# A change to a kernel

A Trainium2 kernel in Tile for eight cores. Each change is traced through the code before it is run; then its result is given, and at the end why.

## The inputs

From the reference program:

~~~python
D_MODEL = 2048
BATCH = 1
SEQ = 512
DEPTH = 1
CHUNK = 64
N_META = 16
FRONT_PAD = CHUNK - N_META
Q_BLOCK = 128
EPS = 1e-6
RET_WIDTH = D_MODEL // 2
RET_DV = 128
RET_HEADS = RET_WIDTH // RET_DV
RET_DK = 128
RET_QK = RET_HEADS * RET_DK
DIFF_WIDTH = D_MODEL // 2
DIFF_DH = 64
DIFF_DV = 2 * DIFF_DH
DIFF_HEADS = DIFF_WIDTH // DIFF_DV
DIFF_QK = DIFF_HEADS * 2 * DIFF_DH
MIX_WIDTH = RET_WIDTH + DIFF_WIDTH
IN_SIZES = [RET_QK, RET_QK, RET_WIDTH, RET_WIDTH, DIFF_QK, DIFF_QK, DIFF_WIDTH, DIFF_WIDTH]
IN_WIDTH = sum(IN_SIZES)
kernel_name = 'hymba_retention_diffattn_chunk_causal'
_drawn_inputs = setup_float32
def setup_float32(seed: int = 0) -> dict:
    key = jax.random.key(0)
    ks = jax.random.split(key, 13)
    f32 = jnp.float32
    return {
        'x': jax.random.normal(ks[0], (BATCH, SEQ, D_MODEL), f32),
        'meta_tokens': jax.random.normal(ks[1], (N_META, D_MODEL), f32),
        'norm_g': 1.0 + 0.01 * jax.random.normal(ks[2], (DEPTH, D_MODEL), f32),
        'w_in': jax.random.normal(ks[3], (DEPTH, D_MODEL, IN_WIDTH), f32) * D_MODEL ** -0.5,
        'w_out': jax.random.normal(ks[4], (DEPTH, MIX_WIDTH, D_MODEL), f32) * MIX_WIDTH ** -0.5,
        'ret_norm_g': 1.0 + 0.01 * jax.random.normal(ks[5], (DEPTH, RET_WIDTH), f32),
        'diff_norm_g': 1.0 + 0.01 * jax.random.normal(ks[6], (DEPTH, DIFF_WIDTH), f32),
        'lambda_q1': 0.1 * jax.random.normal(ks[7], (DEPTH, DIFF_DH), f32),
        'lambda_k1': 0.1 * jax.random.normal(ks[8], (DEPTH, DIFF_DH), f32),
        'lambda_q2': 0.1 * jax.random.normal(ks[9], (DEPTH, DIFF_DH), f32),
        'lambda_k2': 0.1 * jax.random.normal(ks[10], (DEPTH, DIFF_DH), f32),
        'final_norm_g': 1.0 + 0.01 * jax.random.normal(ks[11], (D_MODEL,), f32),
    }
def setup_float32(seed=0):
    import zlib
    import numpy as np
    out = dict(_drawn_inputs(seed))
    spreads = {}
    factors = {'norm_g': 5.747,
     'ret_norm_g': 55.812,
     'diff_norm_g': 64.0,
     'lambda_q1': 26.864,
     'lambda_k1': 41.952,
     'lambda_q2': 28.925,
     'lambda_k2': 43.862,
     'final_norm_g': 33.7}
    for name, (base, spread) in spreads.items():
        noise = np.random.default_rng([zlib.crc32(name.encode()), seed]).standard_normal(out[name].shape)
        drawn = base * np.exp(spread * noise) if base else spread * noise
        out[name] = __import__('jax').numpy.asarray(drawn.astype(out[name].dtype))
    for name, factor in factors.items():
        out[name] = (out[name] * factor).astype(out[name].dtype)
    return out
def setup_inputs():
    return {k: jnp.asarray(v).astype(jnp.bfloat16) for k, v in setup_float32(0).items()}
~~~

## The kernel

This version passes the check below.

~~~python
import numpy as np
import ml_dtypes
import concourse.bass as bass
from concourse import mybir
BF = mybir.dt.bfloat16
U16 = mybir.dt.uint16
F32 = mybir.dt.float32
ACT = mybir.ActivationFunctionType
ALU = mybir.AluOpType
AX = mybir.AxisListType
D = 2048
KT = 16
NM = 16
EPS = 1e-6
LAM_INIT = 0.8 - 0.6 * float(np.exp(-0.3 * 0))
NEG = -1e30
OCLIP = 2.0**66
OVER = 2.0**108
LMAX = 88.7
LAMCLIP = 2.0**115
def input_shard_spec():
    return {
        "x": (None, ("core_a", "core_b", "hbm"), None),
        "w_out": (None, None, ("core_a", "core_b", "hbm")),
        "ret_norm_g": (None, ("core_a", "core_b", "hbm")),
        "diff_norm_g": (None, ("core_a", "core_b", "hbm")),
        "final_norm_g": (("core_a", "core_b", "hbm"),),
    }
def _tables():
    bf = ml_dtypes.bfloat16
    p = np.arange(128)
    tab = np.zeros((8, 128, 1152), np.float32)
    lin = np.zeros((8, 2, 528), np.float32)
    pos = 48 + np.arange(528)
    for h in range(8):
        s8 = 2.0 ** (2 - h)
        t, s = p[:, None], p[None, :]
        c = np.where(s > t, -2.0 * s8 * (s - t), 0.0)
        c = np.where((t < 64) & (s >= 64), NEG, c)
        tab[h, :, :128] = c
        lg = np.log(np.float32(1.0 - 2.0 ** (-5.0 - h)))
        s, tt = p[:, None], np.arange(512)[None, :]
        dec = np.exp(lg * np.abs(tt - s)) * 128.0**-0.5
        dec = np.where((s >= 64) & (tt < 64), 0.0, dec)
        tab[h, :, 128:640] = dec
        tab[h, :NM, 640:] = np.exp(lg * ((64 + np.arange(512))[None, :] - (48 + np.arange(NM))[:, None])) * 128.0**-0.5
        lin[h, 0] = s8 * 64 * (pos // 64)
        lin[h, 1] = s8 * (pos % 64)
    return tab.astype(bf), lin.astype(bf)
def kernel(tc, ins, outs):
    nc = tc.nc
    out = outs[0]
    x, w_in, w_out = ins["x"], ins["w_in"], ins["w_out"]
    tab_np, lin_np = _tables()
    tab_d = nc.inline_tensor(tab_np, name="tab_const")
    lin_d = nc.inline_tensor(lin_np, name="lin_const")
    def after(inst, other, why):
        tc.add_manual_dep(inst.ins, other.ins.name, mybir.DependencyInfo(mybir.DependencyClass.Sync, mybir.DependencyReason.DATA), reason=why)
    with (
        tc.sbuf_pool(name="const", bufs=1) as cp,
        tc.sbuf_pool(name="work", bufs=3) as wk,
        tc.psum_pool(name="ptr", bufs=2) as ptr,
        tc.psum_pool(name="ppp", bufs=3) as ppp,
        tc.psum_pool(name="pat", bufs=3) as pat,
        tc.manual_schedule(),
    ):
        def psT(shape, nm, dt=BF):
            return ptr.tile(shape, dt, name=nm, tag="tr")
        def psP(shape, nm):
            return ppp.tile(shape, F32, name=nm, tag="pp")
        def psA(shape, nm):
            return pat.tile(shape, F32, name=nm, tag="at")
        xl = cp.tile([80, D], BF, name="xl")
        gv = cp.tile([18, 128], BF, name="gv")
        ws = {g: cp.tile([128, KT, 128], BF, name=f"w_{g}") for g in ("rq", "rk", "dq", "dk")}
        wv = cp.tile([128, KT, 256], BF, name="wv")
        wg = cp.tile([128, KT, 256], BF, name="wg")
        wo = cp.tile([128, KT, 256], BF, name="wo")
        tab = cp.tile([128, 1024], BF, name="tab")
        tabc = cp.tile([128, 128], BF, name="tabc")
        xa = cp.tile([64, 8, 256], BF, name="xa")
        xs = cp.tile([128, 4, 256], BF, name="xs")
        gfin = cp.tile([128, 256], BF, name="gfin")
        lqk = cp.tile([1, 4, 64], BF, name="lqk")
        qd0 = cp.tile([128, 512], BF, name="qd0")
        qd1 = cp.tile([128, 512], BF, name="qd1")
        kd0 = cp.tile([128, 528], BF, name="kd0")
        kd1 = cp.tile([128, 528], BF, name="kd1")
        xq = [cp.tile([128, 4, 528], BF, name=f"xq{q}") for q in range(4)]
        mineq = [cp.tile([128, 4, 64], BF, name=f"mineq{q}") for q in range(4)]
        rbc = cp.tile([128, 528], F32, name="rbc")
        rsend = cp.tile([128, 64], F32, name="rsend")
        ev = [cp.tile([128, 8, 2, 128], BF, name=f"ev{i}") for i in range(4)]
        mine = [cp.tile([128, 2, 128], BF, name=f"mine{i}") for i in range(4)]
        fin = [cp.tile([128, 8, 260 if i == 3 else 258], U16, name=f"fin{i}") for i in range(4)]
        pay = [cp.tile([128, 260 if i == 3 else 258], U16, name=f"pay{i}") for i in range(4)]
        def wload(dst, sec, k0=0, k1=KT):
            src = w_in[0, k0 * 128:k1 * 128, bass.ds(pid * 128 + sec * 1024, 128)].rearrange("(k p) c -> p k c", p=128)
            return nc.sync.dma_start(out=dst, in_=src)
        pid = nc.sync.partition_id()
        nc.scalar.dma_start(out=xl[0:64, :], in_=x[0, :, :])
        nc.scalar.dma_start(out=gv[0:16, :], in_=ins["norm_g"][0, :].rearrange("(k p) -> k p", p=128))
        nc.scalar.dma_start(out=xl[64:80, :], in_=ins["meta_tokens"][:, :])
        wload(ws["dq"][:], 4)
        wload(ws["dk"][:, 0:4, :], 5, 0, 4)
        nc.scalar.preload_act_table(ACT.Exp)
        idf = cp.tile([128, 128], F32, name="idf")
        idb = cp.tile([128, 128], BF, name="idb")
        onesf = cp.tile([128, 128], F32, name="onesf")
        oneb = cp.tile([1, 1], BF, name="oneb")
        mhalf = cp.tile([128, 2], F32, name="mhalf")
        vmT = cp.tile([128, 2, 128], BF, name="vmT")
        nc.gpsimd.memset(idf[:], 0.0)
        nc.gpsimd.affine_select(out=idf[:], in_=idf[:], compare_op=ALU.not_equal, fill=1.0, base=0, pattern=[[-1, 128]], channel_multiplier=1)
        nc.vector.memset(mhalf[:], -0.5)
        nc.vector.tensor_copy(out=idb[:], in_=idf[:])
        nc.vector.memset(onesf[:], 1.0)
        nc.vector.memset(oneb[:], 1.0)
        nc.vector.memset(qd0[64:128, :], 1.0)
        nc.vector.memset(kd1[0:64, :], 0.0)
        nc.vector.memset(qd1[0:64, :], 0.0)
        nc.vector.memset(qd1[0:2, :], 1.0)
        groups = [list(range(8))]
        with tc.collective(replica_groups=groups, shared_outs=[t[:] for t in xq + ev + fin + [rbc, xa]], sems=14) as cc:
            for j, nm in enumerate(("lambda_q1", "lambda_k1", "lambda_q2", "lambda_k2")):
                nc.gpsimd.dma_start(out=lqk[:, j, :], in_=ins[nm][:, :])
            gT = cp.tile([128, 18], F32, name="gT")
            ssq = cp.tile([80, 1], F32, name="ssq")
            rs = cp.tile([80, 1], F32, name="rs")
            junk = cp.tile([80, D], BF, name="junk")
            dgx = cp.tile([80, 80], F32, name="dgx")
            pg = psT([128, 16], "pg")
            nc.tensor.transpose(pg[:], gv[0:16, :], idb[0:16, 0:16])
            nc.vector.tensor_copy(out=gT[:, 0:16], in_=pg[:])
            nc.scalar.activation(out=junk[0:64, :], in_=xl[0:64, :], func=ACT.Square, accum_out=ssq[0:64, :])
            nc.scalar.activation(out=junk[64:80, :], in_=xl[64:80, :], func=ACT.Square, accum_out=ssq[64:80, :])
            evq = []
            for q in range(4):
                if q % 2 == 0:
                    pt = psT([128, 8, 64], "pt")
                o = 4 * (q % 2)
                for kk in range(4):
                    k = 4 * q + kk
                    nc.tensor.transpose(pt[:, o + kk, :], xl[0:64, k * 128:(k + 1) * 128], idb[0:64, 0:64])
                gb = gT[:, 4 * q:4 * q + 4].unsqueeze(2).to_broadcast([128, 4, 64])
                evq.append(nc.vector.tensor_tensor(out=mineq[q][:], in0=pt[:, o:o + 4, :], in1=gb, op=ALU.mult))
            def send_x(q):
                inc = cc.remote_dma_broadcast_einops(xq[q][:, :, 16:528], mineq[q][:], remote_sem=cc.sems[q], repeat="R p k t -> S p k (R t)")
                cc.wait_inc(cc.sems[q], inc, acquire=[xq[q][:, :, 16:528]])
            send_x(0)
            send_x(1)
            def stats(p0, p1, dst):
                n = p1 - p0
                nc.gpsimd.tensor_scalar(out=rs[p0:p1, :], in0=ssq[p0:p1, :], scalar1=1.0 / D, scalar2=EPS, op0=ALU.mult, op1=ALU.add)
                nc.gpsimd.tensor_tensor(out=rs[p0:p1, :], in0=rs[p0:p1, :], in1=mhalf[p0:p1, 0:1], op=ALU.pow)
                dgi = nc.vector.tensor_scalar(out=dgx[p0:p1, 0:n], in0=idf[p0:p1, p0:p1], scalar1=rs[p0:p1, :], scalar2=None, op0=ALU.mult)
                pr = psA([128, 80], "pr")
                nc.tensor.matmul(pr[:, 0:n], lhsT=onesf[p0:p1, :], rhs=dgx[p0:p1, 0:n], start=True, stop=True)
                nc.vector.tensor_copy(out=dst, in_=pr[:, 0:n])
                return dgi
            dgi = stats(0, 64, rsend[:])
            stats(64, 80, rbc[:, 0:16])
            send_x(2)
            send_x(3)
            inc = cc.remote_dma_broadcast_einops(rbc[:, 16:528], rsend[:], remote_sem=cc.sems[4], repeat="R p t -> S p (R t)")
            cc.wait_inc(cc.sems[4], inc, acquire=[rbc[:, 16:528]])
            nc.gpsimd.memset(vmT[:], 0.0)
            ptm = psT([128, 16, 16], "ptm")
            for k in range(KT):
                nc.tensor.transpose(ptm[:, k, :], xl[64:80, k * 128:(k + 1) * 128], idb[64:80, 64:80])
            for q in range(4):
                gm = gT[:, 4 * q:4 * q + 4].unsqueeze(2).to_broadcast([128, 4, 16])
                nc.vector.tensor_tensor(out=xq[q][:, :, 0:16], in0=ptm[:, 4 * q:4 * q + 4, :], in1=gm, op=ALU.mult)
            rhl = cp.tile([1, 2, 528], BF, name="rhl")
            nc.gpsimd.tensor_copy(out=rhl[:, 0, :], in_=rbc[0:1, :])
            nc.gpsimd.tensor_tensor(out=rhl[:, 1, :], in0=rbc[0:1, :], in1=rhl[:, 0, :], op=ALU.subtract)
            after(wload(ws["dk"][:, 4:8, :], 5, 4, 8), evq[0], "between the x quarters")
            after(wload(ws["dk"][:, 8:16, :], 5, 8, 16), evq[1], "between the x quarters")
            after(wload(ws["rk"][:, 0:8, :], 1, 0, 8), dgi, "behind the x exchange")
            nc.sync.dma_start(out=kd0[64:66, :], in_=lin_d[bass.ds(pid, 1), :, :].rearrange("o p f -> (o p) f"))
            nc.sync.dma_start(out=kd1[0:2, :], in_=lin_d[bass.ds(pid, 1), :, :].rearrange("o p f -> (o p) f"))
            nc.sync.dma_start(out=tabc[:], in_=tab_d[bass.ds(pid, 1), :, 0:128].rearrange("o p f -> (o p) f"))
            wload(ws["rk"][:, 8:16, :], 1, 8, 16)
            wload(ws["rq"][:], 0)
            wload(wv[:, :, 0:128], 2)
            wload(wv[:, :, 128:256], 6)
            nc.sync.dma_start(out=tab[:], in_=tab_d[bass.ds(pid, 1), :, 128:1152].rearrange("o p f -> (o p) f"))
            nc.sync.dma_start(out=gv[16:17, :], in_=ins["ret_norm_g"][:, :])
            nc.sync.dma_start(out=gv[17:18, :], in_=ins["diff_norm_g"][:, :])
            wload(wg[:, :, 0:128], 3)
            wload(wg[:, :, 128:256], 7)
            nc.sync.dma_start(out=wo[:], in_=w_out[0].rearrange("(k p) c -> p k c", p=128))
            nc.sync.dma_start(out=gfin[:], in_=ins["final_norm_g"].rearrange("(o c) -> o c", o=1).to_broadcast([128, 256]))
            rqT = cp.tile([128, 512], BF, name="rqT")
            rkT = cp.tile([128, 528], BF, name="rkT")
            def xcol(k, a, n):
                return xq[k // 4][:, k % 4, a:a + n]
            QSPAN = ((16, 256), (272, 256))
            KSPAN = ((0, 272), (272, 256))
            def proj_T(ps, w, span, k0, k1):
                a, n = span
                for k in range(k0, k1):
                    nc.tensor.matmul(ps[:, 0:n], lhsT=w[:, k, :], rhs=xcol(k, a, n), start=k == 0, stop=k == KT - 1)
            def evac(dst, ps, p0, p1, span, c0):
                a, n = span
                nc.vector.tensor_tensor(out=dst[p0:p1, c0:c0 + n], in0=ps[p0:p1, 0:n], in1=rbc[p0:p1, a:a + n], op=ALU.mult)
            acc = [psP([128, 512], "pj") for _ in range(3)] + [psA([128, 512], "pj")]
            plan = [("dq", QSPAN[0]), ("dk", KSPAN[0]), ("dk", KSPAN[1]), ("dq", QSPAN[1])]
            order = {0: (0, 3, 1, 2), 1: (0, 3, 1, 2), 2: (0, 3, 1, 2), 3: (0, 1, 2, 3)}
            for q in range(4):
                for m in order[q]:
                    proj_T(acc[m], ws[plan[m][0]], plan[m][1], 4 * q, 4 * q + 4)
            AT = {}
            ST = {}
            nlam = cp.tile([128, 1], F32, name="nlam")
            def scores(i, c):
                nk = 16 + 128 * (i + 1)
                pieces = [(0, nk)] if nk <= 512 else [(0, 272), (272, nk)]
                npc = len(pieces)
                if c == 0:
                    l = wk.tile([128, 2, 2], F32, name="l", tag="l", bufs=4)
                    ST[i] = (l, [], npc)
                l, P, _ = ST[i]
                q, k, kp = (qd0, kd0, 66) if c == 0 else (qd1, kd1, 128)
                mx = wk.tile([128, 2], F32, name="mx", tag="mx", bufs=4)
                bias = wk.tile([128, 1], F32, name="bias", tag="bias", bufs=4)
                Pt = wk.tile([128, 528], BF, name=f"P{c}", tag=f"P{c}", bufs=3)
                pss = []
                for j, (a, b) in enumerate(pieces):
                    ps = psA([128, 512], "sc")
                    last = b == nk
                    nc.tensor.matmul(ps[:, 0:b - a], lhsT=q[0:kp, 128 * i:128 * i + 128], rhs=k[0:kp, a:b], start=True, stop=not last)
                    if last:
                        nc.tensor.matmul(ps[:, b - a - 128:b - a], lhsT=idb[:], rhs=tabc[:], start=False, stop=True)
                    nc.vector.tensor_reduce(out=mx[:, j:j + 1], in_=ps[:, 0:b - a], axis=AX.X, op=ALU.max)
                    pss.append(ps)
                if npc == 2:
                    nc.vector.tensor_scalar(out=bias[:], in0=mx[:, 0:1], scalar1=mx[:, 1:2], scalar2=-0.125, op0=ALU.max, op1=ALU.mult)
                else:
                    nc.vector.tensor_scalar(out=bias[:], in0=mx[:, 0:1], scalar1=-0.125, scalar2=None, op0=ALU.mult)
                for j, (a, b) in enumerate(pieces):
                    nc.scalar.activation(out=Pt[:, a:b], in_=pss[j][:, 0:b - a], func=ACT.Exp, scale=0.125, bias=bias[:], accum_out=l[:, c, j:j + 1])
                P.append(Pt)
            DG = {}
            def weights(i):
                l, P, npc = ST[i]
                r = wk.tile([128, 2], F32, name="r", tag="r", bufs=4)
                if npc == 2:
                    nc.vector.tensor_tensor(out=r[:], in0=l[:, :, 0], in1=l[:, :, 1], op=ALU.add)
                    nc.vector.reciprocal(out=r[:], in_=r[:])
                else:
                    nc.vector.reciprocal(out=r[:], in_=l[:, :, 0])
                dg0 = wk.tile([128, 128], BF, name="dg0", tag="dg0", bufs=2)
                dg1 = wk.tile([128, 128], BF, name="dg1", tag="dg1", bufs=2)
                nc.vector.tensor_scalar(out=dg0[:], in0=idb[:], scalar1=r[:, 0:1], scalar2=None, op0=ALU.mult)
                nc.vector.tensor_scalar(out=dg1[:], in0=idb[:], scalar1=r[:, 1:2], scalar2=nlam[:], op0=ALU.mult, op1=ALU.mult)
                DG[i] = (dg0, dg1)
            def combine(i):
                P = ST[i][1]
                dg0, dg1 = DG[i]
                at = cp.tile([128, 128 * (i + 2)], BF, name=f"at{i}")
                blocks = [0] + [16 + 128 * j for j in range(i + 1)]
                for g0 in range(0, len(blocks), 4):
                    grp = blocks[g0:g0 + 4]
                    pt = psA([128, 512], "pat")
                    for m, a in enumerate(grp):
                        nc.tensor.matmul(pt[:, 128 * m:128 * m + 128], lhsT=P[0][:, a:a + 128], rhs=dg0[:], start=True, stop=False)
                        nc.tensor.matmul(pt[:, 128 * m:128 * m + 128], lhsT=P[1][:, a:a + 128], rhs=dg1[:], start=False, stop=True)
                    n = 128 * len(grp)
                    nc.scalar.copy(out=at[:, 128 * g0:128 * g0 + n], in_=pt[:, 0:n])
                AT[i] = at
            rcol = cp.tile([128, 5], F32, name="rcol")
            ljunk = cp.tile([1, 64], F32, name="ljunk")
            lsum = cp.tile([1, 2], F32, name="lsum")
            lexp = cp.tile([1, 2], F32, name="lexp")
            lneg = cp.tile([1, 1], F32, name="lneg")
            for j in range(2):
                nc.vector.scalar_tensor_tensor(out=ljunk[:], in0=lqk[:, 2 * j, :], scalar=1.0, in1=lqk[:, 2 * j + 1, :], op0=ALU.mult, op1=ALU.mult, accum_out=lsum[:, j:j + 1])
            nc.vector.tensor_scalar_min(out=lsum[:], in0=lsum[:], scalar1=LMAX)
            nc.scalar.activation(out=lexp[:], in_=lsum[:], func=ACT.Exp)
            nc.vector.scalar_tensor_tensor(out=lneg[:], in0=lexp[:, 1:2], scalar=-LAM_INIT, in1=lexp[:, 0:1], op0=ALU.add, op1=ALU.subtract)
            nc.vector.tensor_scalar(out=lneg[:], in0=lneg[:], scalar1=LAMCLIP, scalar2=-LAMCLIP, op0=ALU.min, op1=ALU.max)
            pl = psA([128, 1], "pl")
            nc.tensor.matmul(pl[:], lhsT=onesf[0:1, :], rhs=lneg[:], start=True, stop=True)
            pk = [psP([128, 512], "pk") for _ in range(2)]
            proj_T(pk[0], ws["rk"], KSPAN[0], 0, 8)
            evac(qd0, acc[0], 0, 64, QSPAN[0], 0)
            evac(kd0, acc[1], 0, 64, KSPAN[0], 0)
            evac(qd1, acc[0], 64, 128, QSPAN[0], 0)
            evac(kd1, acc[1], 64, 128, KSPAN[0], 0)
            nc.vector.tensor_copy(out=nlam[:], in_=pl[:])
            scores(0, 0)
            scores(0, 1)
            evac(qd0, acc[3], 0, 64, QSPAN[1], 256)
            evac(qd1, acc[3], 64, 128, QSPAN[1], 256)
            proj_T(pk[1], ws["rk"], KSPAN[1], 0, 8)
            scores(1, 0)
            scores(1, 1)
            evac(kd0, acc[2], 0, 64, KSPAN[1], 272)
            evac(kd1, acc[2], 64, 128, KSPAN[1], 272)
            proj_T(pk[0], ws["rk"], KSPAN[0], 8, 16)
            nc.scalar.copy(out=rkT[:, 0:272], in_=pk[0][:, 0:272])
            weights(0)
            scores(2, 0)
            scores(2, 1)
            proj_T(pk[1], ws["rk"], KSPAN[1], 8, 16)
            combine(0)
            weights(1)
            nc.scalar.copy(out=rkT[:, 272:528], in_=pk[1][:, 0:256])
            pc = psT([128, 5], "pc", F32)
            for i, c0 in enumerate((16, 144, 272, 400, 0)):
                for j in range(2):
                    nc.tensor.matmul(pc[:, i:i + 1], lhsT=rhl[:, j, c0:c0 + 128], rhs=oneb[:], start=j == 0, stop=j == 1)
            nc.vector.tensor_copy(out=rcol[:], in_=pc[:])
            pq = [psP([128, 512], "pq") for _ in range(2)]
            proj_T(pq[0], ws["rq"], QSPAN[0], 0, 8)
            combine(1)
            scores(3, 0)
            weights(2)
            proj_T(pq[0], ws["rq"], QSPAN[0], 8, 16)
            scores(3, 1)
            evac(rqT, pq[0], 0, 128, QSPAN[0], 0)
            proj_T(pq[1], ws["rq"], QSPAN[1], 0, 8)
            combine(2)
            weights(3)
            proj_T(pq[1], ws["rq"], QSPAN[1], 8, 16)
            evac(rqT, pq[1], 0, 128, QSPAN[1], 256)
            V = {}
            vm = cp.tile([128, 256], BF, name="vm")
            AR = {}
            PV = {}
            arm = cp.tile([128, 512], BF, name="arm")
            def values(i, k0=0, k1=KT):
                if k0 == 0:
                    PV[i] = psP([128, 512], "pv")
                for k in range(k0, k1):
                    nc.tensor.matmul(PV[i][:, 0:256], lhsT=xcol(k, 16 + 128 * i, 128), rhs=wv[:, k, :], start=k == 0, stop=k == KT - 1)
                if k1 == KT:
                    v = cp.tile([128, 256], BF, name=f"v{i}")
                    nc.scalar.activation(out=v[:], in_=PV[i][:, 0:256], func=ACT.Copy, scale=rcol[:, i:i + 1])
                    V[i] = v
            def ret_scores(j):
                n = 512 - 128 * j
                ps = psA([128, 512], "rsc")
                nc.tensor.matmul(ps[:, 0:n], lhsT=rkT[:, 16 + 128 * j:144 + 128 * j], rhs=rqT[:, 128 * j:512], start=True, stop=True)
                ar = cp.tile([128, n], BF, name=f"ar{j}")
                nc.vector.scalar_tensor_tensor(out=ar[:], in0=ps[:, 0:n], scalar=rcol[:, j:j + 1], in1=tab[:, 0:n], op0=ALU.mult, op1=ALU.mult)
                AR[j] = ar
            values(0, 0, 8)
            ret_scores(0)
            values(0, 8, 16)
            combine(3)
            ret_scores(1)
            psm = psP([128, 2, 16], "pvm")
            for h in range(2):
                for k in range(KT):
                    nc.tensor.matmul(psm[:, h, :], lhsT=wv[:, k, 128 * h:128 * h + 128], rhs=xcol(k, 0, 16), start=k == 0, stop=k == KT - 1)
            nc.vector.tensor_tensor(out=vmT[:, :, 0:16], in0=psm[:], in1=rbc[:, 0:16].unsqueeze(1).to_broadcast([128, 2, 16]), op=ALU.mult)
            ps = psA([128, 512], "rscm")
            nc.tensor.matmul(ps[:], lhsT=rkT[:, 0:128], rhs=rqT[:], start=True, stop=True)
            nc.vector.scalar_tensor_tensor(out=arm[:], in0=ps[:], scalar=rcol[:, 4:5], in1=tab[:, 512:1024], op0=ALU.mult, op1=ALU.mult)
            pg2 = psT([128, 18], "pg2")
            nc.tensor.transpose(pg2[:], gv[0:18, :], idb[0:18, 0:18])
            nc.vector.tensor_scalar(out=gT[:, 16:17], in0=pg2[:, 16:17], scalar1=0.5, scalar2=None, op0=ALU.mult)
            nc.vector.tensor_scalar(out=gT[:, 17:18], in0=pg2[:, 17:18], scalar1=0.5 * (1.0 - LAM_INIT), scalar2=None, op0=ALU.mult)
            values(1, 0, 8)
            pt = psT([128, 2, 128], "pvt")
            for h in range(2):
                nc.tensor.transpose(pt[:, h, :], vmT[:, h, :], idb[:])
            nc.scalar.copy(out=vm[:], in_=pt[:].rearrange("p h e -> p (h e)"))
            ret_scores(2)
            ret_scores(3)
            values(1, 8, 16)
            onT = [cp.tile([128, 2, 128], BF, name=f"onT{i}") for i in range(4)]
            ON = {}
            def attend(i):
                at = AT[i]
                po = psA([128, 256], "po")
                nc.tensor.matmul(po[:, 128:256], lhsT=at[:, 0:128], rhs=vm[:, 128:256], start=True, stop=False)
                for j in range(i + 1):
                    nc.tensor.matmul(po[:, 128:256], lhsT=at[:, 128 * (j + 1):128 * (j + 2)], rhs=V[j][:, 128:256], start=False, stop=j == i)
                nc.tensor.matmul(po[:, 0:128], lhsT=arm[:, 128 * i:128 * i + 128], rhs=vm[:, 0:128], start=True, stop=False)
                for j in range(i + 1):
                    nc.tensor.matmul(po[:, 0:128], lhsT=AR[j][:, 128 * (i - j):128 * (i - j) + 128], rhs=V[j][:, 0:128], start=False, stop=j == i)
                st = wk.tile([128, 6], F32, name="st", tag="st", bufs=4)
                mv = wk.tile([128, 3], F32, name="mv", tag="mv", bufs=4)
                sc = wk.tile([128, 2], F32, name="sc2", tag="sc2", bufs=4)
                jk = wk.tile([128, 128], F32, name="jk", tag="jk", bufs=2)
                dss = wk.tile([128, 1], F32, name="dss", tag="dss", bufs=4)
                od = wk.tile([128, 128], F32, name="od", tag="od", bufs=2)
                on = wk.tile([128, 256], BF, name="on", tag="on", bufs=2)
                nc.vector.tensor_scalar(out=od[:], in0=po[:, 128:256], scalar1=OCLIP, scalar2=-OCLIP, op0=ALU.min, op1=ALU.max)
                nc.scalar.activation(out=jk[:], in_=od[:], func=ACT.Square, scale=2.0**-10, accum_out=dss[:])
                nc.vector.bn_stats(out=st[:], in_=po[:, 0:128])
                nc.vector.bn_aggr(out=mv[:, 0:2], in_=st[:])
                nc.vector.tensor_scalar(out=mv[:, 2:3], in0=dss[:], scalar1=OVER, scalar2=2.0**13, op0=ALU.min, op1=ALU.mult)
                nc.gpsimd.tensor_scalar(out=sc[:], in0=mv[:, 1:3], scalar1=EPS, scalar2=None, op0=ALU.add)
                nc.gpsimd.tensor_tensor(out=sc[:], in0=sc[:], in1=mhalf[:], op=ALU.pow)
                nc.vector.scalar_tensor_tensor(out=sc[:, 1:2], in0=dss[:], scalar=OVER, in1=sc[:, 1:2], op0=ALU.is_lt, op1=ALU.mult)
                nc.vector.tensor_scalar(out=on[:, 128:256], in0=od[:], scalar1=sc[:, 1:2], scalar2=None, op0=ALU.mult)
                nc.vector.tensor_scalar(out=on[:, 0:128], in0=po[:, 0:128], scalar1=mv[:, 0:1], scalar2=sc[:, 0:1], op0=ALU.subtract, op1=ALU.mult)
                ON[i] = on
            def turn(i):
                pt = psT([128, 2, 128], "pon")
                for h in range(2):
                    nc.tensor.transpose(pt[:, h, :], ON[i][:, 128 * h:128 * h + 128], idb[:])
                for h in range(2):
                    nc.scalar.activation(out=onT[i][:, h, :], in_=pt[:, h, :], func=ACT.Copy, scale=gT[:, 16 + h:17 + h])
            PG = {}
            def gate_mm(i, h):
                if h == 0:
                    PG[i] = psP([128, 2, 128], "pgate")
                for k in range(KT):
                    nc.tensor.matmul(PG[i][:, h, :], lhsT=wg[:, k, 128 * h:128 * h + 128], rhs=xcol(k, 16 + 128 * i, 128), start=k == 0, stop=k == KT - 1)
            def gate_mix(i):
                a = 16 + 128 * i
                z = wk.tile([128, 2, 128], BF, name="z", tag="z", bufs=2)
                th = wk.tile([128, 2, 128], BF, name="th", tag="th", bufs=2)
                zo = wk.tile([128, 2, 128], BF, name="zo", tag="zo", bufs=2)
                nc.vector.tensor_tensor(out=z[:], in0=PG[i][:], in1=rbc[:, a:a + 128].unsqueeze(1).to_broadcast([128, 2, 128]), op=ALU.mult)
                nc.scalar.activation(out=th[:], in_=z[:], func=ACT.Tanh, scale=0.5)
                nc.vector.tensor_tensor(out=zo[:], in0=z[:], in1=onT[i][:], op=ALU.mult)
                nc.vector.scalar_tensor_tensor(out=mine[i][:], in0=th[:], scalar=1.0, in1=zo[:], op0=ALU.add, op1=ALU.mult)
                inc = cc.remote_dma_broadcast_einops(ev[i][:].rearrange("p r h t -> p r (h t)"), mine[i][:].rearrange("p h t -> p (h t)"), remote_sem=cc.sems[5 + i], repeat="R p f -> S p R f")
                cc.wait_inc(cc.sems[5 + i], inc, acquire=[ev[i][:]])
            def outproj(i):
                nh = 2 if i == 3 else 1
                w = 256 // nh
                for h in range(nh):
                    c0 = h * w
                    py = psP([128, 256], "py")
                    nc.tensor.matmul(py[:, 0:w], lhsT=idb[:], rhs=xs[:, i, c0:c0 + w], start=True, stop=False)
                    for k in range(KT):
                        nc.tensor.matmul(py[:, 0:w], lhsT=ev[i][:, k % 8, k // 8, :], rhs=wo[:, k, c0:c0 + w], start=False, stop=k == KT - 1)
                    hj = wk.tile([128, 256], BF, name="hj", tag="hj", bufs=2)
                    nc.scalar.activation(out=hj[:, 0:w], in_=py[:, 0:w], func=ACT.Square, accum_out=pay[i][:, 256 + 2 * h:258 + 2 * h].bitcast(F32))
                    hg = nc.vector.tensor_tensor(out=pay[i][:, c0:c0 + w].bitcast(BF), in0=py[:, 0:w], in1=gfin[:, c0:c0 + w], op=ALU.mult)
                inc = cc.remote_dma_broadcast_einops(fin[i][:], pay[i][:], remote_sem=cc.sems[9 + i], repeat="R p f -> S p R f")
                cc.wait_inc(cc.sems[9 + i], inc, acquire=[fin[i][:]])
                return hg
            FS = {}
            def factor(i):
                fs = wk.tile([128, 1], F32, name="fs", tag="fs", bufs=4)
                nc.vector.tensor_reduce(out=fs[:], in_=fin[i][:, :, 256:].bitcast(F32), axis=AX.XY, op=ALU.add)
                nc.gpsimd.tensor_scalar(out=fs[:], in0=fs[:], scalar1=1.0 / D, scalar2=EPS, op0=ALU.mult, op1=ALU.add)
                nc.gpsimd.tensor_tensor(out=fs[:], in0=fs[:], in1=mhalf[:, 0:1], op=ALU.pow)
                FS[i] = fs
            def store(i, a=0, b=8):
                if a == 0:
                    OT[i] = wk.tile([128, 8, 256], BF, name="ot", tag="ot", bufs=4)
                nc.vector.tensor_scalar(out=OT[i][:, a:b, :], in0=fin[i][:, a:b, 0:256].bitcast(BF), scalar1=FS[i][:], scalar2=None, op0=ALU.mult)
                rows = out[0, 128 * i:128 * i + 128, :].rearrange("p (r f) -> p r f", r=8)
                return nc.sync.dma_start(out=rows[:, a:b, :], in_=OT[i][:, a:b, :])
            OT = {}
            attend(0)
            inc = cc.remote_dma_broadcast_einops(xa[:], xl[0:64, :].rearrange("p (s f) -> p s f", s=8), remote_sem=cc.sems[13], rearrange="R p S f -> S p R f")
            cc.wait_inc(cc.sems[13], inc, acquire=[xa[:]])
            for h in range(2):
                nc.sync.dma_start(out=xs[64 * h:64 * h + 64, :, :], in_=xa[:, h::2, :])
            values(2)
            attend(1)
            values(3)
            turn(0)
            attend(2)
            gate_mm(0, 0)
            turn(1)
            attend(3)
            gate_mm(0, 1)
            gate_mix(0)
            turn(2)
            gate_mm(1, 0)
            gate_mm(1, 1)
            turn(3)
            gate_mix(1)
            for i in (2, 3):
                gate_mm(i, 0)
                gate_mm(i, 1)
                gate_mix(i)
            outproj(0)
            outproj(1)
            factor(0)
            store(0)
            outproj(2)
            factor(1)
            hg3 = outproj(3)
            after(store(1), hg3, "behind the last exchange")
            factor(2)
            store(2)
            factor(3)
            store(3, 0, 4)
            store(3, 4, 8)
~~~

## The check

Each version is built for the chip and then run in the instruction-level simulator with its race detector on. The run must end, and the outputs must be finite and agree with the reference within bounds. A version can fail by a data race, a semaphore race, a deadlock, NaN or inf, wrong values, a read of memory that it has not written, or a refusal by the build. The simulator fills memory that was never written with NaN and refuses most reads of bytes that still belong to an earlier tile. Tile gives a tile its slot at its first write; tiles of one tag take their slots in the order in which the code first writes them, while other ready work may be reordered; a deadlock over slots is found when the kernel is built.

## Change 1, to the kernel above

~~~diff
--- before.py
+++ after.py
@@ -149,34 +149,38 @@
                 cc.wait_inc(cc.sems[q], inc, acquire=[xq[q][:, :, 16:528]])
             send_x(0)
             send_x(1)
-            def stats(p0, p1, dst):
+            def stats(p0, p1):
                 n = p1 - p0
                 nc.gpsimd.tensor_scalar(out=rs[p0:p1, :], in0=ssq[p0:p1, :], scalar1=1.0 / D, scalar2=EPS, op0=ALU.mult, op1=ALU.add)
                 nc.gpsimd.tensor_tensor(out=rs[p0:p1, :], in0=rs[p0:p1, :], in1=mhalf[p0:p1, 0:1], op=ALU.pow)
-                dgi = nc.vector.tensor_scalar(out=dgx[p0:p1, 0:n], in0=idf[p0:p1, p0:p1], scalar1=rs[p0:p1, :], scalar2=None, op0=ALU.mult)
+                return nc.vector.tensor_scalar(out=dgx[p0:p1, 0:n], in0=idf[p0:p1, p0:p1], scalar1=rs[p0:p1, :], scalar2=None, op0=ALU.mult)
+            def spread(p0, p1, dst):
+                n = p1 - p0
                 pr = psA([128, 80], "pr")
                 nc.tensor.matmul(pr[:, 0:n], lhsT=onesf[p0:p1, :], rhs=dgx[p0:p1, 0:n], start=True, stop=True)
-                nc.vector.tensor_copy(out=dst, in_=pr[:, 0:n])
-                return dgi
-            dgi = stats(0, 64, rsend[:])
-            stats(64, 80, rbc[:, 0:16])
+                return nc.vector.tensor_copy(out=dst, in_=pr[:, 0:n])
+            stats(0, 64)
+            spread(0, 64, rsend[:])
+            stats_meta = stats(64, 80)
             send_x(2)
             send_x(3)
+            vz = nc.gpsimd.memset(vmT[:], 0.0)
+            after(vz, stats_meta, "the statistics follow the first keys' load")
             inc = cc.remote_dma_broadcast_einops(rbc[:, 16:528], rsend[:], remote_sem=cc.sems[4], repeat="R p t -> S p (R t)")
             cc.wait_inc(cc.sems[4], inc, acquire=[rbc[:, 16:528]])
-            nc.gpsimd.memset(vmT[:], 0.0)
-            ptm = psT([128, 16, 16], "ptm")
-            for k in range(KT):
-                nc.tensor.transpose(ptm[:, k, :], xl[64:80, k * 128:(k + 1) * 128], idb[64:80, 64:80])
-            for q in range(4):
-                gm = gT[:, 4 * q:4 * q + 4].unsqueeze(2).to_broadcast([128, 4, 16])
-                nc.vector.tensor_tensor(out=xq[q][:, :, 0:16], in0=ptm[:, 4 * q:4 * q + 4, :], in1=gm, op=ALU.mult)
+            def meta_columns():
+                ptm = psT([128, 16, 16], "ptm")
+                for k in range(KT):
+                    nc.tensor.transpose(ptm[:, k, :], xl[64:80, k * 128:(k + 1) * 128], idb[64:80, 64:80])
+                for q in range(4):
+                    gm = gT[:, 4 * q:4 * q + 4].unsqueeze(2).to_broadcast([128, 4, 16])
+                    nc.vector.tensor_tensor(out=xq[q][:, :, 0:16], in0=ptm[:, 4 * q:4 * q + 4, :], in1=gm, op=ALU.mult)
             rhl = cp.tile([1, 2, 528], BF, name="rhl")
             nc.gpsimd.tensor_copy(out=rhl[:, 0, :], in_=rbc[0:1, :])
             nc.gpsimd.tensor_tensor(out=rhl[:, 1, :], in0=rbc[0:1, :], in1=rhl[:, 0, :], op=ALU.subtract)
             after(wload(ws["dk"][:, 4:8, :], 5, 4, 8), evq[0], "between the x quarters")
             after(wload(ws["dk"][:, 8:16, :], 5, 8, 16), evq[1], "between the x quarters")
-            after(wload(ws["rk"][:, 0:8, :], 1, 0, 8), dgi, "behind the x exchange")
+            after(wload(ws["rk"][:, 0:8, :], 1, 0, 8), stats_meta, "behind the x exchange")
             nc.sync.dma_start(out=kd0[64:66, :], in_=lin_d[bass.ds(pid, 1), :, :].rearrange("o p f -> (o p) f"))
             nc.sync.dma_start(out=kd1[0:2, :], in_=lin_d[bass.ds(pid, 1), :, :].rearrange("o p f -> (o p) f"))
             nc.sync.dma_start(out=tabc[:], in_=tab_d[bass.ds(pid, 1), :, 0:128].rearrange("o p f -> (o p) f"))
@@ -209,6 +213,9 @@
             order = {0: (0, 3, 1, 2), 1: (0, 3, 1, 2), 2: (0, 3, 1, 2), 3: (0, 1, 2, 3)}
             for q in range(4):
                 for m in order[q]:
+                    if q == 0 and m == 1:
+                        spread(64, 80, rbc[:, 0:16])
+                        meta_columns()
                     proj_T(acc[m], ws[plan[m][0]], plan[m][1], 4 * q, 4 * q + 4)
             AT = {}
             ST = {}
~~~

### Trace

1. The diff, hunk by hunk.
 - `stats(p0, p1)` loses its `dst`; it keeps two Pool ops on `rs` and the Vector write of `dgx`, and returns that write.
 - `spread(p0, p1, dst)` takes the ones-matmul into `pr` (tag "at") and the copy to `dst`.
 - The call for rows 0 to 63 stays whole. For rows 64 to 79 only `stats` stays, and its result becomes `stats_meta`.
 - The memset of `vmT` moves ahead of the `sems[4]` broadcast, with a manual edge from `stats_meta`.
 - The meta transposes (`ptm`, tag "tr") and the writes of `xq[q][:, :, 0:16]` become `meta_columns()`.
 - The `rk` load's edge changes from `dgi` to `stats_meta`.
 - The projection loop calls `spread(64, 80, rbc[:, 0:16])` and `meta_columns()` at `q == 0 and m == 1`.

2. Split of `stats`. Does each `dgx` slice still precede its matmul? Rows 0 to 63, columns 0 to 63 are written by `stats(0, 64)` and read by the next call. Rows 64 to 79, columns 0 to 15 are written by `stats(64, 80)` and read later in the loop. The two slices share no partition. `onesf[64:80, :]` and `dgx[64:80, 0:16]` both start at partition 64 with K = 16, as they did before. The operands are thus unchanged, and the split by itself is sound.

3. Tag "at", 3 slots. First writes now run `pr` for rows 0 to 63, then `acc[3]`, then `pr` for rows 64 to 79, then `pl`. With `order[0] = (0, 3, 1, 2)`, m = 0 writes `acc[0]` (tag "pp"), m = 3 writes `acc[3]`, and m = 1 comes third, so the second `pr` is written after `acc[3]`. The three slots hold `pr`, `pj`, `pr`. `pl` needs one back, and the first `pr` is released by its copy into `rsend`, which waits on nothing later. No slot cycle forms.

4. Tag "tr", 2 slots. The order is `pg`, `pt`, `pt`, `ptm`, then `pc`, both before and after. `ptm` takes the slot of the first `pt`, whose readers are the `evq` multiplies for q = 0 and 1. Those need only `xl`, `idb` and `gT`. No cycle here either.

5. Moved meta columns against the projections. Who reads `xq[q][:, :, 0:16]` first? m = 0 uses `QSPAN[0] = (16, 256)` and m = 3 uses `QSPAN[1] = (272, 256)`; neither touches columns 0 to 15. m = 1 uses `KSPAN[0] = (0, 272)`, which does, and `meta_columns()` is called immediately before that `proj_T`, filling all four quarters. The remote broadcast fills 16 to 527, disjoint bytes. Closed by the `if q == 0 and m == 1:` placement.

6. Moved writer of `rbc[:, 0:16]`. Its readers must be listed: `evac(kd0, acc[1], ..., KSPAN[0], 0)` and the `kd1` twin, the `vmT` multiply with `rbc[:, 0:16]`, and the two `rhl` lines. The `evac` calls and the `vmT` multiply stand after the projection loop, hence after the new writer. The `rhl` lines are
 `nc.gpsimd.tensor_copy(out=rhl[:, 0, :], in_=rbc[0:1, :])` and
 `nc.gpsimd.tensor_tensor(out=rhl[:, 1, :], in0=rbc[0:1, :], in1=rhl[:, 0, :], op=ALU.subtract)`.
 They remain directly after the definition of `meta_columns`, ahead of the weight loads and the loop.

7. Has anything written `rbc[0:1, 0:16]` by then? `rbc` is a `bufs=1` tile of [128, 528] in float32. Up to the `rhl` lines its only writer is the `sems[4]` broadcast, whose destination is `rbc[:, 16:528]`; `acquire=[rbc[:, 16:528]]` covers the same range. `spread(0, 64, rsend[:])` writes `rsend`. The removed call `stats(64, 80, rbc[:, 0:16])` was the writer of columns 0 to 15, and its replacement stands in the loop, later in the code. No memset of `rbc` appears.

8. Could the dependency tracking move the writer ahead? Dependences come from access history in code order: the Pool read is recorded first and the Vector copy to `rbc[:, 0:16]` afterwards, so the pair becomes a write-after-read. The copy is made to wait for the Pool read. That orders the two accesses, so it is no data race, and it makes the wrong order certain: 16 floats, 64 bytes of partition 0, are read before any write on every schedule.

9. Follow the bytes. They are NaN by the simulator's fill, so if the read went through, `rhl[:, 0, 0:16]` and `rhl[:, 1, 0:16]` would become NaN. The `pc` loop ends with `c0 = 0`, i = 4, where `lhsT=rhl[:, j, 0:128]` would put NaN into `pc[0:16, 4:5]`, then `rcol[0:16, 4:5]`. `arm` takes `scalar=rcol[:, 4:5]`, so its rows 0 to 15 would be NaN, and each `po[:, 0:128]` contracts over them. The values are consumed, not discarded. The meta value path uses `rbc[:, 0:16]` directly and would be right.

10. Remaining places. `vz` is a Pool memset on SBUF waiting on a Vector op that itself waits on earlier Pool ops in `stats`; all of these precede it on the queue, so no cycle. `vmT[:, :, 0:16]` is overwritten much later, with the full memset ordered before it. The `rk` load now waits for `stats_meta`, which depends on `xl`, `ssq` and `idf`, none of them on that load. Semaphore indices and increments are untouched.

11. Weighing. Slots, the projection's column order and the manual edges hold. One fault is certain: the `rhl` copy reads `rbc[0:1, 0:16]` before its relocated writer. It precedes any NaN in an output, which would be only its consequence. The forecast is a failure by reading never-written memory at the first `rhl` line.

Verdict before the run: it reads memory that it has not written, or goes out of bounds (chance of passing: 3 in 100).

### Result

The version read memory that it had not written, or went out of bounds.

~~~text
concourse.bass_interp.WorkerFailure: Worker process crashed during simulation: 1 (exit code 1), 2 (exit code 1)
Worker 1 raised RuntimeError: Attempt to read data for sbuf tensor rbc_138 (id: 33) accessed memory that's partially uninitialized
(The other workers' errors are in this exception's `raised`, and on stderr.)
~~~

## Trying a fix

Steps 6 to 8 already found this fault. The message calls `rbc_138` partially uninitialized: likely columns 0 to 15 of `rbc[0:1, :]`. Moving `spread(64, 80, rbc[:, 0:16])` set it off. Both `rhl` lines must follow that call; moving them keeps the split and its placement.

~~~diff
--- before.py
+++ after.py
@@ -177,6 +177,4 @@
                     nc.vector.tensor_tensor(out=xq[q][:, :, 0:16], in0=ptm[:, 4 * q:4 * q + 4, :], in1=gm, op=ALU.mult)
             rhl = cp.tile([1, 2, 528], BF, name="rhl")
-            nc.gpsimd.tensor_copy(out=rhl[:, 0, :], in_=rbc[0:1, :])
-            nc.gpsimd.tensor_tensor(out=rhl[:, 1, :], in0=rbc[0:1, :], in1=rhl[:, 0, :], op=ALU.subtract)
             after(wload(ws["dk"][:, 4:8, :], 5, 4, 8), evq[0], "between the x quarters")
             after(wload(ws["dk"][:, 8:16, :], 5, 8, 16), evq[1], "between the x quarters")
@@ -216,4 +214,6 @@
                     if q == 0 and m == 1:
                         spread(64, 80, rbc[:, 0:16])
+                        nc.gpsimd.tensor_copy(out=rhl[:, 0, :], in_=rbc[0:1, :])
+                        nc.gpsimd.tensor_tensor(out=rhl[:, 1, :], in0=rbc[0:1, :], in1=rhl[:, 0, :], op=ALU.subtract)
                         meta_columns()
                     proj_T(acc[m], ws[plan[m][0]], plan[m][1], 4 * q, 4 * q + 4)
~~~

The Pool copy now reads columns 0 to 15 after their Vector writer in code order, and columns 16 to 527 after the `sems[4]` count, so all 528 are written. No Pool instruction is passed in the move, and all sends of the first phase stay ahead. The `pc` matmuls come much later. No tile or count is added. What remains is a second fault hidden by the first, such as in the delayed meta columns, and it looks unlikely. Chance of passing: 90 in 100.

The patched version passed the check.

The run confirms that the patched version passes with its race detector on; it was not run on a chip. The fault is cured: `rhl` now depends on the copy into `rbc[:, 0:16]`, an order that its data need. Nothing of the change is given up, and the code shows no other place to mend. The split, the delayed meta columns and the moved `vmT` memset were tested only together, so none is proven alone.

## Why change 1 failed

The rule comes from Tile's access history: a read depends on the writes that stand above it in the code, and a write placed below it becomes a write-after-read that waits for the read. Before the change, `stats(64, 80, rbc[:, 0:16])` stood above both `rhl` lines and protected them.

A chip would be harmed too. By the code, whatever stood in those bytes would pass through `rhl`, `pc` and `rcol[:, 4:5]` into `arm`, scaling the retention scores of the meta tokens (not run).

The trace in hindsight. The forecast was right. Steps 6 to 8 decided it: the list of readers of `rbc[:, 0:16]`, the single earlier writer of columns 16 to 527, and the write-after-read. The doubts closed in steps 3 to 5 and 10 fit the patched version, which keeps the split, the moved meta columns and the moved `vmT` memset.

To carry over. When a change defers the write of one slice of a tile, list every reader whose range covers any byte of that slice, reads of the whole tile among them, and check that each one that needs the new value stands below the new writer in the code.
